# A change to a kernel

A Trainium2 kernel in Tile. Each change is traced through the code before it is run; then its result is given, and at the end why.

## The inputs

From the reference program:

~~~python
D_MODEL = 1024
BATCH = 1
SEQ = 512
DEPTH = 1
ATTN_HEADS = 8
ATTN_HEAD_DIM = 64
ATTN_WIDTH = ATTN_HEADS * ATTN_HEAD_DIM
KV_LATENT = 128
IDX_HEADS = 8
IDX_HEAD_DIM = 64
TOPK_MAX = 256
Q_BLOCK = 128
POOL_WINDOWS = (2, 4, 8, 16)
POOL_GROUP = 128
POOL_WIDTH = len(POOL_WINDOWS) * POOL_GROUP
N_EXPERTS = 32
TOP_K_EXPERTS = 4
D_FF = 1024
SWIGLU_LIMIT = 7.0
SWIGLU_ALPHA = 1.702
MOE_BLOCK = 128
DEEPNORM_ALPHA = (2.0 * DEPTH) ** 0.25
DEEPNORM_BETA = (8.0 * DEPTH) ** -0.25
LN_EPS = 1e-5
N_MOD = 6
IN_SIZES = (ATTN_WIDTH, KV_LATENT, IDX_HEADS * IDX_HEAD_DIM, IDX_HEAD_DIM, IDX_HEADS, POOL_WIDTH, 2 * D_MODEL)
IN_COLS = sum(IN_SIZES)
kernel_name = 'hybrid_dsa_pool_moe_deepnorm_block'
_drawn_inputs = setup_inputs
def setup_inputs(seed: int = 0) -> dict:
    key = jax.random.key(seed)
    ks = jax.random.split(key, 24)
    f32 = jnp.float32
    L, D, E, F, R = DEPTH, D_MODEL, N_EXPERTS, D_FF, KV_LATENT
    nrm = lambda k, shape, s: jax.random.normal(k, shape, f32) * s
    return {
        'x': nrm(ks[0], (BATCH, SEQ, D), 1.0),
        'c': nrm(ks[1], (BATCH, D), 1.0),
        'w_ada': nrm(ks[2], (L, D, N_MOD * D), 0.5 * D ** -0.5),
        'b_ada': nrm(ks[3], (L, N_MOD * D), 0.01),
        'w_in': nrm(ks[4], (L, D, IN_COLS), D ** -0.5),
        'kv_norm_g': 1.0 + nrm(ks[5], (L, R), 0.02),
        'w_uk': nrm(ks[6], (L, R, ATTN_HEADS, ATTN_HEAD_DIM), R ** -0.5),
        'w_uv': nrm(ks[7], (L, R, ATTN_HEADS, ATTN_HEAD_DIM), R ** -0.5),
        'w_pool_group': nrm(ks[8], (L, len(POOL_WINDOWS), POOL_GROUP, POOL_GROUP), POOL_GROUP ** -0.5),
        'pool_scale': 1.0 + nrm(ks[9], (L, POOL_WIDTH), 0.02),
        'w_branch_attn': nrm(ks[10], (L, ATTN_WIDTH, D), ATTN_WIDTH ** -0.5),
        'w_branch_pool': nrm(ks[11], (L, POOL_WIDTH, D), POOL_WIDTH ** -0.5),
        'w_out': nrm(ks[12], (L, D, D), D ** -0.5 * DEEPNORM_BETA),
        'ln1_g': 1.0 + nrm(ks[13], (L, D), 0.02),
        'ln1_b': nrm(ks[14], (L, D), 0.02),
        'w_router': nrm(ks[15], (L, D, E), D ** -0.5),
        'b_router': nrm(ks[16], (L, E), 0.01),
        'w_gate_up': nrm(ks[17], (L, E, D, 2 * F), D ** -0.5),
        'b_gate_up': nrm(ks[18], (L, E, 2 * F), 0.01),
        'w_down': nrm(ks[19], (L, E, F, D), F ** -0.5 * DEEPNORM_BETA),
        'b_down': nrm(ks[20], (L, E, D), 0.01),
        'ln2_g': 1.0 + nrm(ks[21], (L, D), 0.02),
        'ln2_b': nrm(ks[22], (L, D), 0.02),
    }
def setup_inputs(seed=0):
    import zlib
    import numpy as np
    out = dict(_drawn_inputs(seed))
    spreads = {}
    factors = {'b_ada': 5.966,
     'kv_norm_g': 34.57,
     'pool_scale': 119.619,
     'b_router': 22.889,
     'b_gate_up': 55.741,
     'b_down': 39.512,
     'ln2_g': 21.023,
     'ln2_b': 21.408}
    for name, (base, spread) in spreads.items():
        noise = np.random.default_rng([zlib.crc32(name.encode()), seed]).standard_normal(out[name].shape)
        drawn = base * np.exp(spread * noise) if base else spread * noise
        out[name] = __import__('jax').numpy.asarray(drawn.astype(out[name].dtype))
    for name, factor in factors.items():
        out[name] = (out[name] * factor).astype(out[name].dtype)
    return out
~~~

## The kernel

This version passes the check below. Parts that the changes do not touch are left out, as marked.

~~~python
# ... lines 1 to 5 stand in the diff
from concourse.masks import make_identity
from concourse._compat import with_exitstack
import concourse._compat as _compat
def _quiet(msg, *args, **kwargs):
    pass
_compat.warn_once_per_call_stack = _quiet
_compat.log.warn_once_per_call_stack = _quiet
bass.log.warn_once_per_call_stack = _quiet
F32 = mybir.dt.float32
FR = mybir.dt.float32r
# ... lines 16 to 18 left out
OP = mybir.AluOpType
AX = mybir.AxisListType
P = 128
S = 512
D = 1024
KD = D // P
NT = S // P
H = 8
HD = 64
R = 128
E = 32
FF = 1024
TOPK = 128
Q0, CK0, QI0, KI0, WI0, U0, G0 = 0, 512, 640, 1152, 1216, 1224, 1736
# ... lines 33 to 38 left out
SWI = 1.702
PAD = 16
NB = 4
# ... lines 42 to 47 stand in the diff
KINDS = "NNNNNNNNTNNTNNWWWWWWWWWWWWNNNNNN"
FIRST = 1
TRIPLE, WIDE, NARROW = (tuple(j for j in range(E) if KINDS[j] == kind) for kind in "TWN")
RANKED = tuple(range(FIRST)) + TRIPLE + WIDE + NARROW[FIRST:]
@with_exitstack
def tile_hybrid_block(ctx, tc, x, c, w_ada, b_ada, w_in, kv_norm_g, w_uk, w_uv, w_pool_group,
                      pool_scale, w_branch_attn, w_branch_pool, w_out, ln1_g, ln1_b, w_router,
                      b_router, w_gate_up, b_gate_up, w_down, b_down, ln2_g, ln2_b, out):
    nc = tc.nc
    x2, out2 = x[0], out[0]
    w_ada, w_in = w_ada[0], w_in[0]
    w_gate_up, b_gate_up, w_down, b_down = w_gate_up[0], b_gate_up[0], w_down[0], b_down[0]
    psum = ctx.enter_context(tc.tile_pool(name="psum", bufs=1, space=bass.MemoryType.PSUM))
    consts = ctx.enter_context(tc.tile_pool(name="consts", bufs=1))
# ... lines 62 to 68 stand in the diff
    def bank(tag, shape=None, dt=F32):
        bufs = {"a": 4, "b": 2, "c": 2}[tag]
        return psum.tile(shape or [P, 512], dt, name="ps_" + tag, tag=tag, bufs=bufs)
    def raw_tile(shape):
        return stream.tile(shape, F32, name="raw", tag="raw", bufs=RAW)
    def slot(shape, tag, dt=F32, bufs=1, name=None):
        pool = stream if tag in LASTING else ft_last if tag in LAST else ft
        return pool.tile(shape, dt, name=name or tag, tag=tag, bufs=bufs)
    def kept(shape, name, dt=F32, bufs=1):
        return keep.tile(shape, dt, name=name, tag=name, bufs=bufs)
    class Feed:
        def __init__(self):
            self.queue, self.tiles, self.inflight, self.marks, self.limit = [], {}, 0, set(), RAW - 1
        def add(self, key, load, ring=True, after=None):
            self.queue.append((key, load, ring, after))
        def pump(self):
            while self.queue:
                key, load, ring, after = self.queue[0]
                if (ring and self.inflight >= self.limit) or (after is not None and after not in self.marks):
                    return
                self.queue.pop(0)
                self.tiles[key] = load()
                self.inflight += ring
# ... lines 92 to 94 left out
        def mark(self, name):
            self.marks.add(name)
            self.pump()
    class Weights:
        def __init__(self, at):
            self.at = at
        def gate_up(self, rows):
            def load(w, k):
                nc.sync.dma_start(w, self.matrix(w_gate_up)[k * P:(k + 1) * P, :])
            return [lambda w, k=k: load(w, k) for k in rows]
# ... lines 105 to 123 left out
    def phases_of():
        order, late = [], None
        for j in range(E):
# ... lines 127 to 130 left out
            late = ("D", j)
# ... lines 132 to 136 left out
    class Stream:
        def __init__(self, sources, slots, early=()):
# ... lines 139 to 141 left out
        def load(self, more):
            for _ in range(more):
# ... lines 144 to 151 left out
                src, kind = self.sources.pop(0)
# ... lines 153 to 180 left out
        def next(self, ahead=AHEAD):
            if self.spent is not None:
                self.release(self.spent)
                self.spent = None
            while self.parts < ahead + 1 and self.unsplit():
                self.fetch()
            c = self.queue.pop(0)
            if not c["whole"]:
                self.parts -= 1
            if not c["done"]:
                self.spent = c
            return c
    def raw_slot(shape=(P, 2048), dt=F32, name="raw"):
        return raw_tile(list(shape))
# ... lines 195 to 197 left out
    part_tags, part_turn = {"w_hi": ("C0", "C1", "w_hi"), "w_lo": ("C3", "B2", "w_lo")}, {"w_hi": 0, "w_lo": 0}
# ... lines 199 to 202 left out
    early_slots = [slot_at(tag) for tag in EARLY + PARTS]
    feed, ada_feed = Feed(), Feed()
    ones = consts.tile([P, 1], F32, name="ones")
# ... lines 206 to 212 left out
    nc.scalar.dma_start(bada, b_ada.rearrange("b (n q) -> (b n) q", q=512))
    def loader(shape, *parts, tile_of=raw_tile, eng=nc.sync):
        def load():
            w = tile_of(shape)
            for view, src in parts:
                eng.dma_start(view(w), src)
            return w
        return load
    whole = lambda w: w
    w_in_v = w_in.rearrange("(k p) n -> p k n", p=P)
    wba = w_branch_attn[0].rearrange("(k p) n -> p k n", p=P)
    wbp = w_branch_pool[0].rearrange("(k p) n -> p k n", p=P)
# ... lines 225 to 259 stand in the diff
            for name, shape, tag, src in rows:
                small[name] = slot(shape, tag, name=name)
                nc.sync.dma_start(small[name], src)
        return load
    feed.add("small", small_loads(("kvg", [P, R], "kvg", kv_norm_g.to_broadcast([P, R])),
                                  ("wuk", [P, 512], "u", w_uk[0].rearrange("r h d -> r (h d)")),
                                  ("wpg", [P, 4, P], "wpg", w_pool_group[0].rearrange("g c d -> c g d"))),
             ring=False)
    add_cols(("q", 0), Q0)
    add_cols(("q", 1), Q0 + 256)
    add_cols(("u", 0), U0)
    add_cols(("u", 1), U0 + 256)
    for g in range(4):
        add_cols(("g", 4 + g), G0 + (4 + g) * 256)
        if g == 1:
            feed.add("late", small_loads(("wuv", [P, 512], "wpg", w_uv[0].rearrange("r h d -> r (h d)")),
                                         ("wrt", [P, KD, E], "condp", w_router[0].rearrange("(k p) e -> p k e", p=P)),
                                         ("brt", [P, E], "brt", b_router.to_broadcast([P, E]))),
                     ring=False, after="pooled")
        if g % 2 == 0:
            feed.add(("bp", g // 2), loader([P, 4, 512], (whole, wbp[:, :, g * 256:g * 256 + 512])))
    for g in range(4):
        add_cols(("g", g), G0 + g * 256)
    for g in range(2):
        feed.add(("ba", g), loader([P, 4, 512], (whole, wba[:, :, g * 512:(g + 1) * 512])))
    for g in range(4):
        feed.add(("wo", g), loader([P, KD, 256], (whole, wo[:, :, g * 256:(g + 1) * 256])))
    feed.limit = RAW
    feed.pump()
    feed.limit = RAW - 1
    ident = consts.tile([P, P], F32, name="ident")
    make_identity(nc, ident)
# ... lines 292 to 294 left out
    ident_b = consts.tile([P, P], BF, name="ident_b")
    nc.vector.tensor_copy(ident_b, ident)
    eps = consts.tile([P, 1], F32, name="eps")
# ... lines 298 to 303 left out
    before = slot([P, P], "before", BF)
    nc.vector.tensor_scalar(before, dist[:, S - P:], 0.0, None, op0=OP.is_gt)
    ones_b = consts.tile([P, P], BF, name="ones_b")
    nc.vector.memset(ones_b, 1.0)
    row = consts.tile([P, 1], F32, name="row")
    nc.gpsimd.iota(row, pattern=[[0, 1]], base=0, channel_multiplier=1, allow_small_or_imprecise_dtypes=True)
    tok_b = consts.tile([P, NT, 3], BF, name="tok_b")
# ... lines 311 to 314 left out
    slots = consts.tile([P, P], BF, name="slots")
    nc.vector.tensor_scalar(slots, dist[:, S - P:], row, 1.0, op0=OP.add, op1=OP.add)
    cols = consts.tile([P, 5], F32, name="cols")
    second_half, spare, tile_of_row, fixed, small_part = (cols[:, i:i + 1] for i in range(5))
    nc.vector.tensor_scalar(second_half, row, float(P // 2), None, op0=OP.is_ge)
    same_half = consts.tile([P, 2, P // 2], BF, name="same_half")
    for i in range(2):
        nc.vector.tensor_scalar(same_half[:, i], second_half.to_broadcast([P, P // 2]), float(i), None, op0=OP.is_equal)
    same_half = same_half.rearrange("p i s -> p (i s)")
    order_row = consts.tile([P, E], F32, name="order_row")
    for r, j in enumerate(RANKED):
        nc.gpsimd.memset(order_row[:, j:j + 1], float(r))
    aux = kept([P, NT, E, 6], "aux", BF)
    for t in range(NT):
        nc.vector.memset(aux[:, t, :, 0:1], float(t))
        nc.vector.tensor_copy(aux[:, t, :, 1:2], row.to_broadcast([P, E]).rearrange("p (e o) -> p e o", o=1))
    nc.vector.memset(aux[:, :, :, 2:3], 1.0)
    nc.vector.tensor_scalar(spare, row, float(S), None, op0=OP.add)
    exps = consts.tile([P, E], F32, name="exps")
    nc.gpsimd.iota(exps, pattern=[[1, E]], base=0, channel_multiplier=0, allow_small_or_imprecise_dtypes=True)
    pick_e = consts.tile([P, E], FR, name="pick_e")
    with nc.allow_low_precision("ones and zeros"):
        nc.vector.tensor_reduce(pick_e, ident.rearrange("p (i e) -> p e i", e=E), axis=AX.X, op=OP.add)
    row32 = consts.tile([P, 1], F32, name="row32")
# ... lines 339 to 341 left out
    in_tile = consts.tile([P, NT], F32, name="in_tile")
    for t in range(NT):
        nc.vector.tensor_scalar(in_tile[:, t:t + 1], tile_of_row, float(t), None, op0=OP.is_equal)
    nc.vector.scalar_tensor_tensor(small_part, in_tile[:, 1:2], -1.0, in_tile[:, 3:4], op0=OP.mult, op1=OP.subtract)
    nc.vector.tensor_scalar(fixed, row32, float(FIRST), float(S * E * 2), op0=OP.is_lt, op1=OP.mult)
    pick8 = consts.tile([72, 8], F32, name="pick8")
    nc.vector.tensor_reduce(pick8, ident[0:72, 0:72].rearrange("p (i b) -> p b i", b=8), axis=AX.X, op=OP.add)
    acc_rows = dram.tile([S + P, D], F32, name="acc_rows")
    mod_parts = dram.tile([8, 8, 512], F32, name="mod_parts")
    h2_rows = dram.tile([S, D], F32, name="h2_rows")
    ps = bank("c")
    nc.tensor.transpose(ps[:, 0:12], cp, ident[0:12, 0:12])
    bps = bank("b", [P, 4, 12])
    for j in range(4):
        nc.tensor.transpose(bps[:, j, :], bada[:, j * P:(j + 1) * P], ident[0:12, 0:12])
    cpT = consts.tile([P, 12], F32, name="cpT")
    nc.scalar.copy(cpT, ps[:, 0:12])
    bcol = slot([P, 4, 12], "bcol")
    nc.scalar.copy(bcol, bps)
    cond = slot([P, 8], "cond")
    nc.scalar.activation(cond, cpT[:, 0:8], AF.Sigmoid)
    nc.vector.tensor_mul(cond, cond, cpT[:, 0:8])
# ... lines 364 to 371 stand in the diff
    h_lo = [slot([P, 4, S], f"A{i + 2}", FR, name="h_lo") for i in range(2)]
    def hh(k):
        return h_hi[k // 4][:, k % 4, :]
    def hl(k):
# ... lines 376 to 385 stand in the diff
                else:
# ... lines 387 to 411 stand in the diff
        eng.tensor_sub(pair[:, 1], view, pair[:, 0].bitcast(F32))
        return pair
    def split_ki(raw, view, width):
        return split(raw, view, width, nc.gpsimd)
    units = [("ki", split_ki, whole, HD + H, True)]
    def add_units(key, n=2):
        for j in range(n):
            units.append((key, split, lambda w, j=j: w[:, :, j * P:(j + 1) * P], P, j == n - 1))
    def add_wide(key, j):
        units.append((key, split, lambda w: w[:, :, j * 256:(j + 1) * 256], 256, j == 1))
    for g in range(2):
        add_units(("qi", g))
    units.append(("ckv", split, whole, R, True))
# ... lines 425 to 435 left out
    pairs = []
    def one_pair():
        key, f, view, width, last = units.pop(0)
        raw = feed.tiles[key]
        if width == 256:
            v = view(raw)
            pair = slot([P, 2, 4, 256], next(wp_tags), FR, name="wp")
            nc.scalar.activation(pair[:, 0], v, AF.Copy)
            nc.vector.tensor_sub(pair[:, 1], v, pair[:, 0].bitcast(F32))
        else:
            pair = f(raw, view(raw) if view else None, width)
        if last:
            feed.done()
        pairs.append(pair)
    def fill_pairs():
        while len(pairs) < 3 and units:
            one_pair()
# ... lines 453 to 508 stand in the diff
    nc.vector.tensor_add(dsel[0], dsel[0], dist[:, S - P:])
    relu = slot([P, 2, S], "relu")
    def score_pair(b, j):
        n, dm = (b + 1) * P, dsel[b]
        ps = [bank("b") for _ in range(2)]
        for i in range(2):
            hp = slice(i * HD, (i + 1) * HD)
            nc.tensor.matmul(ps[i][:, 0:n], qiT[hp, j, b * P:(b + 1) * P], kiT[hp, 0:n],
# ... lines 517 to 538 left out
    def drain(budget):
        cost = 0.0
        if pair_q:
            b, j = pair_q.pop(0)
# ... lines 543 to 545 left out
        while top_q and cost < budget:
            cost += top_round(*top_q.pop(0))
    BUDGET, STEP_BUDGET = 3.6, 3.0
    kiT = slot([P, S], "kiT")
    wiT = slot([HD + H, S], "pooled", name="wiT")
    qiT = slot([P, 4, S], "C1", name="qiT")
    nc.scalar.copy(kiT[0:HD], firsts[0][0:HD])
# ... lines 553 to 561 stand in the diff
    wi = slot([P, NT, H], "wi")
    ckv = slot([P, NT, R], "ckv")
# ... lines 564 to 570 stand in the diff
    nc.vector.tensor_copy(wi, ps)
    pair_q.extend((b, j) for b in (3, 2, 1) for j in range(4))
    def normal_ckv():
        ps = bank("c", [P, NT, R])
        for t in range(NT):
            nc.tensor.transpose(ps[:, t, :], ckvT[:, t * P:(t + 1) * P], ident)
        for t in range(NT):
            nc.scalar.activation(sq, ps[:, t, :], AF.Square, accum_out=ssum[:, t:t + 1])
        nc.vector.tensor_scalar(ssum, ssum, 1.0 / R, EPS, op0=OP.mult, op1=OP.add)
        nc.scalar.activation(ssum, ssum, AF.Sqrt)
        nc.vector.reciprocal(ssum, ssum)
        for t in range(NT):
            nc.vector.scalar_tensor_tensor(ckv[:, t, :], ps[:, t, :], ssum[:, t:t + 1], small["kvg"],
                                           op0=OP.mult, op1=OP.mult)
    qT = slot([P, 4, S], "C0", name="qT")
    wukT = slot([P, 4, P], "bada", name="wukT")
    for j in range(4):
# ... lines 588 to 594 stand in the diff
                nc.tensor.transpose(ps[:, t * P:(t + 1) * P], ckv[:, t, :], ident)
            nc.scalar.copy(ckvT, ps)
        if j == 2:
            ps = bank("c")
# ... lines 599 to 606 stand in the diff
    nc.gpsimd.memset(up[:, 0:PAD], 0.0)
    nc.gpsimd.memset(us[:, :, 0:PAD], 0.0)
    def pool_window(g, ps):
        win = 2 << g
        nc.scalar.copy(up[:, PAD:], ps)
        cur, step, i = up, 1, 0
        while step < win:
# ... lines 614 to 616 left out
        pooled = slot([P, S], "pooled")
        cnt = slot([P, 16], "cnt")
        nc.vector.scalar_tensor_tensor(pooled, cur[:, PAD:], 1.0 / win, up[:, PAD:], op0=OP.mult, op1=OP.subtract)
# ... lines 620 to 622 left out
        nc.vector.tensor_sub(pooled[:, 0:16], cnt, up[:, PAD:PAD + 16])
        return g, pooled
    def pool_linear(g, pooled):
        o = bank("c")
        nc.tensor.matmul(o, small["wpg"][:, g, :], pooled, start=True, stop=True)
        sc = cpT[:, 8 + g:9 + g]
        nc.scalar.activation(yp[0][:, g, :], o, AF.Copy, scale=sc)
        nc.vector.scalar_tensor_tensor(yp[1][:, g, :], o, sc, yp[0][:, g, :].bitcast(F32),
                                       op0=OP.mult, op1=OP.subtract)
    late = None
    for g in range(4):
        ps = proj()
# ... lines 635 to 642 stand in the diff
    yb = [slot([P, 4, S], f"B{2 + i}", name="yb") for i in range(2)]
    def branch(w, i, v):
        ps = bank("a")
        cs = slice(i * P, (i + 1) * P)
        for k in range(4):
            nc.tensor.matmul(ps, w[:, 0, k, cs], v[0][:, k, :], start=(k == 0), stop=False)
            nc.tensor.matmul(ps, w[:, 0, k, cs], v[1][:, k, :], start=False, stop=False)
            nc.tensor.matmul(ps, w[:, 1, k, cs], v[0][:, k, :], start=False, stop=(k == 3))
        return ps
    for g in range(4):
        for i in range(2):
            n = 2 * g + i
            nc.scalar.activation(yb[n // 4][:, n % 4, :], proj(), AF.Sigmoid)
            if late:
# ... lines 657 to 662 stand in the diff
            n = 2 * g + i
            v = yb[n // 4][:, n % 4, :]
            nc.vector.tensor_mul(v, branch(w, i, yp), v)
            drain(0.6)
    def selected(b):
        while any(v[0] == b for v in pair_q + top_q):
            drain(0.1)
    ga = [slot([P, 4, S], tag, name="ga") for tag in ("C3", "D1")]
    def ga_tile(n):
        nc.scalar.copy(ga[n // 4][:, n % 4, :], proj())
    ya_raw = slot([P, 4, S], "C1", name="ya_raw")
    units_at = [(b, g) for b in (3, 0, 2, 1) for g in range(2)]
    ql = [slot([P, 4, P], tag, name="ql") for tag in ("kiT", "pooled")]
# ... lines 676 to 678 left out
    def queries(b):
        qs = slice(b * P, (b + 1) * P)
        for i in range(2):
            hp = slice(i * HD, (i + 1) * HD)
# ... lines 683 to 685 left out
            (nc.scalar.copy if i else nc.vector.tensor_copy)(ql[i], ps)
    def logits(u):
# ... lines 688 to 692 left out
        for i in range(4):
            h = 4 * g + i
            ps = bank("a")
            nc.tensor.matmul(ps[:, 0:n], ql[h % 2][:, h // 2, :], ckvT[:, 0:n], start=True, stop=True)
# ... lines 697 to 699 left out
    def exponentials(u):
        lg, mx, sm = state[u]
        n = (units_at[u][0] + 1) * P
        nc.vector.tensor_reduce(mx, lg[:, :, 0:n], axis=AX.X, op=OP.max, negate=True)
        for i in range(4):
            nc.scalar.activation(lg[:, i, 0:n], lg[:, i, 0:n], AF.Exp, bias=mx[:, i:i + 1],
                                 accum_out=sm[:, i:i + 1])
    def weights(u):
        b, g = units_at[u]
        n = (b + 1) * P
        lg, _, sm = state[u]
# ... lines 711 to 713 left out
    def outputs(u):
# ... lines 715 to 717 left out
        def turn(s):
            ps = bank("c")
            for i in range(4):
                nc.tensor.transpose(ps[:, i * P:(i + 1) * P], lg[:, i, s * P:(s + 1) * P], ident)
            (nc.vector.tensor_copy if s % 2 else nc.scalar.copy)(pT[:, s % 2], ps)
        turn(0)
        for s in range(b + 1):
            if s < b:
                turn(s + 1)
            nc.tensor.matmul(o_ps, ckv[:, s, :], pT[:, s % 2], start=(s == 0), stop=(s == b))
        nc.scalar.copy(oT[:, u % 2], o_ps)
    def values(u):
        b, g = units_at[u]
        ps = bank("b", [P, 2, P])
        for i in range(4):
            h = 4 * g + i
            nc.tensor.matmul(ps[(h % 2) * HD:(h % 2 + 1) * HD, i // 2, :], small["wuv"][:, h * HD:(h + 1) * HD],
                             oT[:, u % 2, i * P:(i + 1) * P], start=True, stop=True)
        nc.scalar.copy(ya_raw[:, 2 * g:2 * g + 2, b * P:(b + 1) * P], ps)
    def later_rows(v):
        nc.sync.dma_start(v[0:64], mod_parts.rearrange("i b q -> (i b) q"))
        nc.sync.dma_start(v[64:72], b_ada[:, 2 * D:].rearrange("b (n q) -> (b n) q", q=512))
        return v
    def mod_row(rows, r):
        ps = bank("c")
        nc.tensor.matmul(ps, pick8[:, r:r + 1].to_broadcast([72, P]), rows, start=True, stop=True)
        return ps
    queries(3)
    selected(3)
    logits(0)
    exponentials(0)
    ga_tile(0)
    for u in range(1, 8):
# ... lines 751 to 756 left out
        exponentials(u)
        if u < 7:
            ga_tile(u)
        values(u - 1)
        drain(STEP_BUDGET)
    prows = later_rows(slot([72, 512], "dsel3", name="prows"))
    weights(7)
    outputs(7)
    values(7)
    ga_tile(7)
    ya = [slot([P, 4, S], f"B{i}", FR, name="ya") for i in range(2)]
    for o in range(2):
        v = ya_raw[:, 2 * o:2 * o + 2, :]
        nc.scalar.activation(ya[0][:, 2 * o:2 * o + 2, :], v, AF.Copy)
# ... lines 771 to 773 left out
    a2, b2 = (slot([P, D], tag, name=name) for tag, name in (("usum", "a2"), ("relu", "b2")))
    g1 = [slot([P, 512], tag, name="gate1") for tag in ("u", "ckvT")]
    nc.gpsimd.dma_start(a2, ln1_g.to_broadcast([P, D]))
    nc.gpsimd.dma_start(b2, ln1_b.to_broadcast([P, D]))
    ln1_cols = slot([P, 2, KD], "inv_n", name="ln1_cols")
    for i, v in enumerate((ln1_g, ln1_b)):
        nc.gpsimd.dma_start(ln1_cols[:, i], v.rearrange("o (k p) -> p (o k)", p=P))
    a1 = [slot([P, 512], tag, name="a1") for tag in ("dist", "wpg")]
    b1 = [slot([P, 512], tag, name="b1") for tag in ("ckv", "bada")]
    for o in range(2):
        for v, src in ((a1[o], ln1_g), (b1[o], ln1_b)):
            nc.sync.dma_start(v, src[:, o * 512:(o + 1) * 512].to_broadcast([P, 512]))
    def residual(t, *engines):
        for o, eng in zip(range(2), engines or (nc.gpsimd, nc.gpsimd)):
            v = x_t[t][:, o * 512:(o + 1) * 512]
            eng.tensor_mul(v, v, a1[o])
            eng.tensor_add(v, v, b1[o])
    def keep_rows(t):
        nc.gpsimd.dma_start(acc_rows[t * P:(t + 1) * P, :], x_t[t])
    def fill_rows(r):
        cs = slice((r % 2) * 512, (r % 2 + 1) * 512)
        ps = mod_row(prows, r)
        if r < 2:
            nc.scalar.copy(g1[r], ps)
        elif r < 4:
            nc.vector.tensor_add(b2[:, cs], b2[:, cs], ps)
        else:
            nc.vector.scalar_tensor_tensor(a2[:, cs], ps, 1.0, a2[:, cs], op0=OP.add, op1=OP.mult)
# ... lines 802 to 820 left out
        ps = branch(w, n % 2, ya)
# ... lines 822 to 863 left out
    def router_weights():
        ps = bank("b", [P, 4, 8])
        for k in range(4):
            nc.tensor.matmul(ps[:, k], prows[:, k * P:(k + 1) * P], pick8, start=True, stop=True)
        cols = slot([P, 2, KD], "cnt", name="rt_cols")
        shift, scale = (ps[:, :, r:r + 2].rearrange("p k h -> p h k") for r in (2, 4))
# ... lines 870 to 875 left out
            nc.vector.tensor_tensor(w_rt[i], small["wrt"], cols[:, i].rearrange("p (k o) -> p k o", o=1).to_broadcast(
                [P, KD, E]), op=OP.mult)
        ps = bank("b", [P, 2, KD * E])
# ... lines 879 to 882 left out
        nc.vector.tensor_add(rt_rows[:, 1], rt_rows[:, 1], small["brt"])
    def turn_v(t, h):
        ps = bank("c", [P, 4, P])
# ... lines 886 to 889 left out
        ps = bank("b", [P, E])
# ... lines 891 to 903 left out
    def expert_in(t):
        for o in range(2):
            cs = slice(o * 512, (o + 1) * 512)
            eng = nc.vector if o == 0 or t == NT - 1 else nc.gpsimd
# ... lines 908 to 911 left out
    def mix_out(t, g):
        ps, (hi, lo), ts = bank("a", [P, 256]), wop[g], slice(t * P, (t + 1) * P)
# ... lines 914 to 918 left out
        cs, o, half = slice(g * 256, (g + 1) * 256), g // 2, slice((g % 2) * 256, (g % 2 + 1) * 256)
# ... lines 920 to 926 left out
        nc.scalar.activation(x_t[t], x_t[t], AF.Identity, scale=rs[t][:, 0:1], bias=rs[t][:, 1:2])
# ... lines 928 to 965 left out
    def mt(shape, tag, dt=F32, bufs=1, name=None):
        return (mp if tag in AT_ONCE else mp_rest).tile(shape, dt, name=name or tag, tag=tag, bufs=bufs)
# ... lines 968 to 992 left out
        at = [i for i in range(len(flags) + 1) if (i > 0 and flags[i - 1]) != (i < len(flags) and flags[i])]
# ... lines 994 to 1038 left out
    def half_T(src, pair, i):
        ps = []
# ... lines 1041 to 1044 left out
        def parts():
            ks = slice(4 * i, 4 * i + 4)
# ... lines 1047 to 1057 left out
    def turned(xg, narrow=False, second=False):
        if narrow:
            xT = mt([P, 4, P], "xT2") if second else mt([P, 4, P], "xT", bufs=2)
# ... lines 1061 to 1063 left out
    def three(ps, a, k, w, n, first, last):
        hi, lo = w["hi"], w["lo"]
        for j in range(4 // n):
            for part, m in ((1, hi), (0, hi), (0, lo)):
                for i in range(n):
                    cs = slice((j * n + i) * 512, (j * n + i + 1) * 512)
                    nc.tensor.matmul(ps[i], a[:, part, k + j, :], m[:, cs], start=first and j == 0 and part == 1,
                                     stop=last and j == 4 // n - 1 and m is lo)
    def both_halves(ps, a, k, w, n, first, last):
        for j in range(4 // (2 * n)):
            c, kk = (k + j) // 4, (k + j) % 4
            for i in range(n):
                for h in range(2):
                    cs = slice((2 * (j * n + i) + h) * 512, (2 * (j * n + i) + h + 1) * 512)
# ... lines 1078 to 1085 left out
    def add_bias(outs, sel, first):
        for out, h, col in outs:
            rows = slice(0, P) if h is None else slice(h * 2 * E, (h + 1) * 2 * E)
            nc.tensor.matmul(out, sel if h is None else sel[rows].to_broadcast([2 * E, P]), bias[rows, col:col + 512],
                             start=first, stop=not first)
    def bias_gu(ps, narrow=False):
# ... lines 1092 to 1094 left out
    def bias_dn(ps, narrow=False):
# ... lines 1096 to 1114 left out
    def swiglu(ps, eng=nc.gpsimd):
# ... lines 1116 to 1131 left out
        for ps, w in zip(pss, wide):
# ... lines 1133 to 1138 left out
    def finish_down(pss, gts, wrs):
        for ps, gt, wr in zip(pss, gts, wrs):
# ... lines 1141 to 1145 left out
            else:
                for h in range(2):
                    rows = slice(h * 64, (h + 1) * 64)
# ... lines 1149 to 1157 left out
    bias, bias_in = mt([P, FF + 512], "bias", FR), mt([P, FF + 512], "aT", name="bias_in")
    def load_bias():
        for r in range(4):
            rows, h = slice(r * E, (r + 1) * E), r // 2
# ... lines 1162 to 1166 left out
        nc.vector.scalar_tensor_tensor(bias, bias.bitcast(F32), small_part, bias_in, op0=OP.mult, op1=OP.add)
    over = {}
    def counts():
        ps = bank("c", [P, E + 1])
# ... lines 1171 to 1184 left out
        nc.vector.scalar_tensor_tensor(scr, key, kc, ones.to_broadcast([P, E]), op0=OP.is_gt, op1=OP.mult,
                                       accum_out=rk)
# ... lines 1187 to 1194 left out
        ps = bank("c", [P, E])
# ... lines 1196 to 1208 left out
        ps = bank("c", [P, 2, P])
        for i in range(2):
            nc.tensor.matmul(ps[:, i], moe["turned"][i], moe["mat"], start=True, stop=True)
# ... lines 1212 to 1216 left out
    def overflow():
# ... lines 1218 to 1231 left out
        src, step = 1, 1
        while step < E:
# ... lines 1234 to 1236 left out
            src, step = dst, step * 2
# ... lines 1238 to 1274 left out
    ps = bank("c", [P, 1, 3])
# ... lines 1276 to 1296 left out
    xT, steps = turned(xg, True)
# ... lines 1298 to 1300 left out
    def first_gates():
        ps = bank("c", [P, 1, 3])
        read(oh0, lambda t: aux[:, t, 0, 3:6], ps[:, 0, :])
        v = mt([P, 1, 3], "sl_v0")
        nc.vector.tensor_copy(v, ps)
        lists[0] = rd0, wr0, gates_of(v, "0")
    prows, gate2 = later_rows(mt([72, 512], "y", bufs=2, name="prows")), mt([P, D], "gate2")
    def second_gate():
        for i in range(2):
            nc.scalar.copy(gate2[:, i * 512:(i + 1) * 512], mod_row(prows, 6 + i))
    hooks = {ph: {} for ph in phases + [("S", j) for j in range(FIRST)]}
    def hook(ph, k, f):
        hooks[ph].setdefault(k, []).append(f)
    first_unit = {j: units.index((j, 0)) for j in range(E)}
    gathered, xTs, acts, aTs = {}, {(0, 0): xT}, {}, {}
    more_units = list(range(1, len(units)))
    def gather():
        while more_units and len(gathered) < 2 and more_units[0] in lists:
            u = more_units.pop(0)
            gathered[u] = tokens(lists[u][0], is_narrow(units[u]))
    def turn_steps(unit):
        fs, narrow = [], is_narrow(unit)
        def begin():
            xTs[unit], steps = turned(gathered.pop(units.index(unit)), narrow, unit[1] > 0)
            fs.extend(steps)
            fs.pop(0)()
        return [begin] + [lambda: fs.pop(0)() for _ in range(1 if narrow else 3)]
    def act_steps(unit):
        fs, narrow = [], is_narrow(unit)
        def begin():
# ... lines 1331 to 1333 left out
            fs.pop(0)()
        return [begin] + [lambda: fs.pop(0)() for _ in range(1 if narrow else 3)]
    def spread(ph, ks, steps):
        for i, f in enumerate(steps):
            hook(ph, ks[i * len(ks) // len(steps)], f)
    for i, (kind, j) in enumerate(phases):
# ... lines 1340 to 1358 left out
        at = max(j - 3, 0)
# ... lines 1360 to 1374 left out
        ps = bank("c", [P, NT, P], BF)
# ... lines 1376 to 1379 left out
    for ph in phases:
# ... lines 1381 to 1391 left out
        _, wr, gt = zip(*[lists[units.index(u)] for u in us])
# ... lines 1393 to 1410 left out
    for h in range(2):
        rows = slice(h * 64, (h + 1) * 64)
# ... lines 1413 to 1417 left out
    def add_last(t, ps):
        for i in range(2):
            rows = slice(i * 64, (i + 1) * 64)
# ... lines 1421 to 1426 left out
    def normal(t, ps, spread):
        rs = scale_of(*spread)
        for i in range(2):
            cs = slice(i * 512, (i + 1) * 512)
            nc.scalar.activation(ys[t][:, cs], ps[i], AF.Identity, scale=rs[:, 0:1], bias=rs[:, 1:2])
    def finished(t, scaler, adder):
        for i, mul, add in zip(range(2), scaler, adder):
            cs = slice(i * 512, (i + 1) * 512)
# ... lines 1435 to 1438 left out
        ps = [[bank(tag) for _ in range(2)] for tag in ("a", "c", "a", "b")]
# ... lines 1440 to 1464 left out
    with tc.For_i(0, n_more, 1):
# ... lines 1466 to 1471 left out
        xT, steps = turned(tokens(lists["l"][0]))
        for f in steps:
            f()
        _, wr, gt = lists["l"]
        ps = [bank("a") for _ in range(4)]
# ... lines 1477 to 1481 left out
        ps = [bank("b") for _ in range(2)]
# ... lines 1483 to 1491 left out
def kernel(**inputs):
# ... lines 1493 to 1497 left out
    for name in _INS:
        a = np.ascontiguousarray(inputs[name])
        arrays[f"in_{name}_dram"] = a
        args.append(nc.dram_tensor(f"in_{name}_dram", a.shape, mybir.dt.from_np(a.dtype),
                                   kind="ExternalInput").ap())
    for i, (shape, dtype) in enumerate(_OUTS):
        args.append(nc.dram_tensor(f"out_{i}_dram", shape, mybir.dt.from_np(np.dtype(dtype)),
# ... lines 1505 to 1509 left out
~~~

## The check

Each version is built for the chip and then run in the instruction-level simulator with its race detector on. The run must end, and the outputs must be finite and agree with the reference within bounds. A version can fail by a data race, a semaphore race, a deadlock, NaN or inf, wrong values, a read of memory that it has not written, or a refusal by the build. The simulator fills memory that was never written with NaN and refuses most reads of bytes that still belong to an earlier tile. Tile gives a tile its slot at its first write; tiles of one tag take their slots in the order in which the code first writes them, while other ready work may be reordered; a deadlock over slots is found when the kernel is built.

## Change 1, to the kernel above

~~~diff
--- before.py
+++ after.py
@@ -1,5 +1,5 @@
 from contextlib import ExitStack
-from itertools import cycle
+from itertools import chain, cycle
 import concourse.bass as bass
 import concourse.tile as tile
 from concourse import mybir
@@ -42,6 +42,7 @@
 RAW, AHEAD = 4, 2
 EARLY, LATE = ("C0", "C1", "C3", "B2"), ("A0", "A1", "A2", "A3")
 PARTS = ("w_hi", "w_lo")
+FIRST_PAIRS = ("C3", "D1", "B2")
 LASTING = EARLY + LATE + PARTS
 AT_ONCE = ("bias", "aT", "p_two", "p_all", "x_le", "p_cnt", "p_kc", "p_rank", "x_scr", "p_pick", "sl_v0", "sl_rd0", "sl_un", "sl_wr0", "xg", "p_mat", "perm_i")
 LAST = ("wp", "usum", "relu", "dist", "wpg", "ckv", "bada")
@@ -62,7 +63,7 @@
     stream = ctx.enter_context(tc.tile_pool(name="stream", bufs=1))
     dram = ctx.enter_context(tc.tile_pool(name="dram", bufs=1, space=bass.MemoryType.DRAM))
     keep = ctx.enter_context(tc.tile_pool(name="keep", bufs=1))
-    front, wp_tags = ExitStack(), cycle(("wp",) + PARTS)
+    front, wp_tags = ExitStack(), chain(("wp",) + PARTS + FIRST_PAIRS, cycle(("wp",) + PARTS))
     ft = front.enter_context(tc.tile_pool(name="front", bufs=1))
     ft_last = front.enter_context(tc.tile_pool(name="front_last", bufs=1))
     ctx.enter_context(tc.manual_schedule())
@@ -225,35 +226,33 @@
     wo = w_out[0].rearrange("(k p) n -> p k n", p=P)
     def ada_src(n, k):
         return w_ada[k * P:(k + 1) * P, n * 2048:(n + 1) * 2048]
-    w_ada_v = w_ada[:, 0:2048].rearrange("(k p) (i o n) -> p k i o n", p=P, i=2, o=2)
+    w_ada_v = w_ada[:, 0:2048].rearrange("(k p) (i o n) -> p k i o n", p=P, i=2, o=4)
     def add_ada1(o):
-        for q in range(4):
-            feed.add(("ada1", o, q), loader([P, 2, 2, 512], *[
-                (lambda w, i=i: w[:, :, i], w_ada_v[:, 2 * q:2 * q + 2, i, o, :]) for i in range(2)]))
+        for q in range(2):
+            feed.add(("ada1", o, q), loader([P, 4, 2, 256], *[
+                (lambda w, i=i: w[:, :, i], w_ada_v[:, 4 * q:4 * q + 4, i, o, :]) for i in range(2)]))
     x_two = [kept([P, 2, D], f"x_{o}") for o in range(2)]
     x_t = [x_two[t // 2][:, t % 2] for t in range(NT)]
-    def load_x():
-        for t in range(NT):
-            nc.sync.dma_start(x_t[t], x2[t * P:(t + 1) * P, :])
-    ADA_SLOTS = ("C3", "D1", "B2", "B3")
+    def load_x(o):
+        cs = slice(o * 256, (o + 1) * 256)
+        for i in range(2):
+            nc.sync.dma_start(x_two[i][:, :, cs], x2[2 * i * P:(2 * i + 2) * P, cs].rearrange("(t p) n -> p t n", p=P))
+    ADA_SLOTS, ADA_AFTER = ("X", "Y", "X", "Y", "X", "X", "X", "X"), (-1, -1, 0, 1, 2, 4, 5, 6)
     def add_ada(g):
-        for j in range(4):
-            ada_feed.add(("ada2", g, j), loader([P, 2048], (whole, ada_src(1 + g // 2, 4 * (g % 2) + j)),
-                                            tile_of=lambda sh, j=j: slot(sh, ADA_SLOTS[j], name="ada2"),
-                                                eng=nc.gpsimd if g else nc.sync),
-                     ring=False, after=("ada2", g - 1))
-    for g in range(4):
+        for j in range(2):
+            ada_feed.add(("ada2", g, j), loader([P, 2048], (whole, ada_src(1 + g // 4, 2 * (g % 4) + j)), tile_of=lambda sh, tag={
+                "X": ("C3", "D1"), "Y": ("B2", "B3")}[ADA_SLOTS[g]][j]: slot(sh, tag, name="ada2"), eng=nc.gpsimd),
+                     ring=False, after=("ada2", ADA_AFTER[g]))
+    for g in range(8):
         add_ada(g)
     def add_cols(key, col, width=256):
         feed.add(key, loader([P, KD, width], (whole, w_in_v[:, :, col:col + width])))
-    add_ada1(0)
-    feed.add("x", load_x, ring=False)
     add_cols("ki", KI0, HD + H)
-    add_cols(("qi", 0), QI0)
-    add_ada1(1)
-    feed.add("ada2", lambda: ada_feed.mark(("ada2", -1)), ring=False)
-    add_cols(("qi", 1), QI0 + 256)
-    add_cols("ckv", CK0, R)
+    for o, cols in enumerate(((("qi", 0), QI0), (("qi", 1), QI0 + 256), ("ckv", CK0, R), None)):
+        feed.add(("x", o), lambda o=o: load_x(o), ring=False)
+        add_ada1(o)
+        if cols:
+            add_cols(*cols)
     small = {}
     def small_loads(*rows):
         def load():
@@ -364,8 +363,8 @@
     condp = slot([P, 8, 32], "condp")
     nc.vector.memset(condp, 0.0)
     nc.vector.tensor_copy(condp[:, :, 0], cond)
-    acc = slot([P, 2, 2, 512], "C0", name="acc")
-    mod1 = slot([P, 2, 2, 4], "mod1")
+    acc = slot([P, 4, 2, 256], "C0", name="acc")
+    mod1 = slot([P, 4, 2, 2], "mod1")
     xT = slot([P, 4, S], "B1", name="xT")
     hv = slot([P, 4, S], "B0", name="hv")
     h_hi = [slot([P, 4, S], f"A{i}", FR, name="h_hi") for i in range(2)]
@@ -376,10 +375,10 @@
         return h_lo[k // 4][:, k % 4, :]
     def ada_sums(o):
         v = acc[:, o].rearrange("p i n -> p (i n)")
-        for q in range(4):
+        for q in range(2):
             w = feed.tiles["ada1", o, q]
-            for i in range(2):
-                k = 2 * q + i
+            for i in range(4):
+                k = 4 * q + i
                 wk = w[:, i].rearrange("p i n -> p (i n)")
                 if k == 0:
                     nc.vector.tensor_scalar(v, wk, cond[:, 0:1], None, op0=OP.mult)
@@ -387,25 +386,23 @@
                     nc.vector.scalar_tensor_tensor(v, wk, cond[:, k:k + 1], v, op0=OP.mult, op1=OP.add)
             feed.done()
     def ada_columns(o):
-        ps = bank("b", [P, 2, 4])
-        for i in range(2):
-            for j in range(4):
+        ps = bank("c", [P, 2, 2])
+        for i in range(2):
+            for j in range(2):
                 nc.tensor.matmul(ps[:, i, j:j + 1], acc[:, o, i, j * P:(j + 1) * P], ones, start=True, stop=True)
-        m = mod1[:, o]
-        nc.vector.tensor_add(m, ps, bcol[:, :, o:4:2].rearrange("p j i -> p i j"))
+        m, js = mod1[:, o], slice(2 * (o % 2), 2 * (o % 2) + 2)
+        nc.vector.tensor_add(m, ps, bcol[:, js, o // 2:4:2].rearrange("p j i -> p i j"))
         nc.vector.tensor_scalar(m[:, 1], m[:, 1], 1.0, None, op0=OP.add)
     def turn_x(k):
         ps = bank("c")
         for t in range(NT):
             nc.tensor.transpose(ps[:, t * P:(t + 1) * P], x_t[t][:, k * P:(k + 1) * P], ident)
-        return ps
-    def modulate(k, src):
-        o, j = k // 4, k % 4
-        nc.vector.tensor_scalar(hv[:, j, :], src, mod1[:, o, 1, j:j + 1], mod1[:, o, 0, j:j + 1],
-                                op0=OP.mult, op1=OP.add)
-        nc.scalar.activation(hh(k), hv[:, j, :], AF.Copy)
-    def modulate_rest(k, eng):
-        eng.tensor_sub(hl(k), hv[:, k % 4, :], hh(k).bitcast(F32))
+        nc.scalar.copy(xT[:, k % 4, :], ps)
+    def modulate(k):
+        m, src = mod1[:, k // 2, :, k % 2:k % 2 + 1], xT[:, k % 4, :]
+        nc.scalar.activation(hh(k), src, AF.Identity, scale=m[:, 1], bias=m[:, 0])
+        nc.vector.tensor_scalar(hv[:, k % 4, :], src, m[:, 1], m[:, 0], op0=OP.mult, op1=OP.add)
+        nc.gpsimd.tensor_sub(hl(k), hv[:, k % 4, :], hh(k).bitcast(F32))
     def split(raw, view, width, eng=nc.vector):
         pair = slot([P, 2, KD, width], next(wp_tags), FR, name="wp")
         nc.scalar.activation(pair[:, 0], view, AF.Copy)
@@ -453,56 +450,48 @@
     def next_pair():
         fill_pairs()
         return pairs.pop(0)
-    def proj_half(ps, w, o):
-        for k in range(4 * o, 4 * o + 4):
+    def proj_part(ps, w, ks):
+        for k in ks:
             nc.tensor.matmul(ps, w[:, 0, k, :], hh(k), start=(k == 0), stop=False)
             nc.tensor.matmul(ps, w[:, 0, k, :], hl(k), start=False, stop=False)
             nc.tensor.matmul(ps, w[:, 1, k, :], hh(k), start=False, stop=(k == KD - 1))
     def proj():
         w = next_pair()
         ps = bank("a")
-        for o in range(2):
-            proj_half(ps, w, o)
+        proj_part(ps, w, range(KD))
         return ps
-    ada_sums(0)
-    ada_columns(0)
-    turned = [turn_x(k) for k in range(2)]
+    firsts = [bank(tag) for tag in "aaaabb"]
+    outs = [firsts[0][0:HD + H]] + firsts[1:]
     one_pair()
-    for k in range(4):
-        modulate(k, turned[k])
-        if k < 2:
-            turned.append(turn_x(k + 2))
-        modulate_rest(k, nc.gpsimd)
-    one_pair()
-    one_pair()
-    firsts = [bank("a") for _ in range(3)]
-    outs = [firsts[0][0:HD + H], firsts[1], firsts[2]]
-    for i in range(3):
-        proj_half(outs[i], pairs[i], 0)
-    for k in range(4, 8):
-        nc.scalar.copy(xT[:, k - 4, :], turn_x(k))
-    ada_sums(1)
-    ada_columns(1)
-    for k in range(4, 8):
-        modulate(k, xT[:, k - 4, :])
-        if k > 4:
-            modulate_rest(k - 1, nc.vector if k % 2 else nc.gpsimd)
-    modulate_rest(7, nc.gpsimd)
-    for i in range(3):
-        proj_half(outs[i], pairs.pop(0), 1)
-    def ada_group(g):
-        n, o = g // 2, g % 2
+    begun = [0] * 6
+    for o in range(4):
+        for k in (2 * o, 2 * o + 1):
+            turn_x(k)
+        ada_sums(o)
+        ada_columns(o)
+        for k in (2 * o, 2 * o + 1):
+            modulate(k)
+        while len(pairs) < min(3 + 2 * o, 6):
+            one_pair()
+        for i, w in enumerate(pairs):
+            proj_part(outs[i], w, range(begun[i], 2 * o + 2))
+            begun[i] = 2 * o + 2
+    pairs.clear()
+    ada_feed.mark(("ada2", -1))
+    def ada_group():
+        g = next(ada_groups)
         ps = [bank(tag) for tag in ("a", "a", "c", "c")]
         for b in range(4):
-            for j in range(4):
-                nc.tensor.matmul(ps[b][32 * j:32 * j + 32, :], condp[:, 4 * o + j, :],
+            for j in range(2):
+                nc.tensor.matmul(ps[b][32 * j:32 * j + 32, :], condp[:, 2 * (g % 4) + j, :],
                                  ada_feed.tiles["ada2", g, j][:, b * 512:(b + 1) * 512],
                                  start=True, stop=True)
         ada_feed.mark(("ada2", g))
         part = raw_tile([P, 4, 512])
         for b in range(4):
-            nc.scalar.copy(part[:, b, :], ps[b])
-        nc.scalar.dma_start(mod_parts[4 * o:4 * o + 4, 4 * n:4 * n + 4, :], part[::32])
+            nc.scalar.copy(part[0:64, b, :], ps[b][0:64])
+        nc.scalar.dma_start(mod_parts[2 * (g % 4):2 * (g % 4) + 2, 4 * (g // 4):4 * (g // 4) + 4, :], part[0:64:32])
+    ada_groups = iter(range(8))
     pair_q, top_q = [], []
     dsel = [slot([P, (b + 1) * P], f"dsel{b}") for b in range(NT)]
     nc.vector.tensor_scalar(dsel[0], dist[:, S - P:], 0.0, -BIG, op0=OP.is_gt, op1=OP.mult)
@@ -553,9 +542,7 @@
     nc.scalar.mul(wiT[HD:], firsts[0][HD:HD + H], H ** -0.5)
     nc.scalar.dma_start(kiT[HD:], kiT[0:HD])
     for j in range(4):
-        nc.scalar.mul(qiT[:, j, :], firsts[1 + j] if j < 2 else proj(), HD ** -0.5)
-        if j == 2:
-            ada_group(0)
+        nc.scalar.mul(qiT[:, j, :], firsts[1 + j], HD ** -0.5)
     zero = slot([P, D], "usum", name="zero")
     nc.vector.memset(zero, 0.0)
     nc.gpsimd.dma_start(acc_rows[S:, :], zero)
@@ -564,7 +551,7 @@
     ckvT = slot([P, S], "ckvT")
     ssum = slot([P, NT], "ssum")
     sq = hv[:, 0, 0:R]
-    nc.scalar.copy(ckvT, proj())
+    nc.scalar.copy(ckvT, firsts[5])
     ps = bank("b", [P, NT, H])
     for t in range(NT):
         nc.tensor.transpose(ps[:, t, :], wiT[HD:, t * P:(t + 1) * P], ident[HD:HD + H, HD:HD + H])
@@ -588,7 +575,6 @@
         nc.scalar.copy(qT[:, j, :], proj())
         if j == 0:
             normal_ckv()
-            ada_group(1)
         if j == 1:
             ps = bank("c")
             for t in range(NT):
@@ -599,8 +585,8 @@
             for i in range(4):
                 nc.tensor.transpose(ps[:, i * P:(i + 1) * P], small["wuk"][:, i * P:(i + 1) * P], ident)
             nc.scalar.mul(wukT, ps.rearrange("p (j r) -> p j r", j=4), HD ** -0.5)
-        if j == 3:
-            ada_group(2)
+        if j % 2:
+            ada_group()
         drain(BUDGET)
     yp = [slot([P, 4, S], tag, FR, name="yp") for tag in ("B0", "B1")]
     up, us = slot([P, PAD + S], "u"), slot([P, 2, PAD + S], "usum")
@@ -635,8 +621,8 @@
         if late:
             pool_linear(*late)
         late = pool_window(g, ps)
-        if g == 2:
-            ada_group(3)
+        if g % 2 == 0:
+            ada_group()
         drain(1.5)
     feed.limit = RAW
     feed.pump()
@@ -657,6 +643,8 @@
                 pool_linear(*late)
                 feed.mark("pooled")
                 late = None
+            if i == 0:
+                ada_group()
             drain(2.6)
         w = next_pair()
         for i in range(2):
~~~

### Trace

1. Hunks in order.
- Imports and `FIRST_PAIRS`: `wp_tags` yields wp, w_hi, w_lo, C3, D1, B2, then cycles over the first three.
- Loads: `ada1` is cut in quarters (o=4, two raw tiles each), `load_x(o)` takes 256 columns, and `ada2` becomes 8 groups of two tiles on slot pairs X (C3, D1) and Y (B2, B3) through the gpsimd queue. The feed order is new.
- `acc` is [P,4,2,256] in C0 and `mod1` is [P,4,2,2].
- `ada_sums`, `ada_columns`, `turn_x` and `modulate` are recut. Columns use a "c" bank.
- Six first projections accumulate in four "a" and two "b" banks.
- `ada_group()` draws from `iter(range(8))`, fills rows 0 to 63 of a raw tile, and writes `mod_parts`.
- Calls move to q j=1,3, pool g=0,2, and the first inner trip of each of the four gate trips (`if i == 0: ada_group()`).

2. Are the quarter indices right? Column i·1024 + o·256 + j·128 + p lies in bias row n = 2i + o//2, block 2(o%2)+j. The code reads `bcol[:, js, o // 2:4:2]`. At o=0 that is blocks 0,1 of rows 0,2. At o=3 it is blocks 2,3 of rows 1,3. Both match. `modulate(k)` uses `mod1[:, k // 2, :, k % 2:...]`, so k=7 reads quarter 3, column 1. The weight view gives k = 4q+i, 0 to 7. Indices close.

3. Is x loaded before it is transposed, and do the raw tiles come in consumption order? Ring order is ki, ada 0 (two), qi0, ada 1 (two), qi1, ada 2 (two), ckv, ada 3 (two). Consumption is `one_pair()` for ki, two ada tiles, two qi0 units, two ada tiles, two qi1 units, two ada tiles, ckv, two ada tiles. That is the same order. The first pump at limit 4 issues ki, x0, ada(0,0), ada(0,1), qi0 and x1. Before o=2, seven tiles are done, so ten are issued and x3 follows ckv. Every `turn_x` has its columns written by an earlier DMA.

4. Do the six open groups collide in PSUM? They occupy separate banks (a×4, b×2), so one group's `start=(k == 0)` cannot clear another's bits. The Trainium skill's PSUM page states that the clear covers only the output's bank and its quadrants. `begun` gives firsts[5] range(0,6) at o=2 and range(6,8) at o=3. `turn_x` and `ada_columns` use only "c". The next "b" tile, for `wi`, comes after firsts[4] and firsts[5] are copied out. No collision.

5. Do the pairs fit? [2,8,128] in four bytes is 8192 bytes, as is [4,512]. Pairs in C3, D1 and B2 are last read at o=3, and `ada_feed.mark(("ada2", -1))` follows. That order is sound.

6. Do the ada2 slots turn over before reuse? Group 2 follows mark 0, group 3 mark 1, group 4 mark 2, and 5 to 7 follow 4 to 6. Y is last read at group 3 (pool g=2), before `yb` takes B2. X is last read by group 7 at the final gate trip, before `ga` takes C3. Count of calls: 2+2+4 = 8. Rows 0 and 32 of `part` are written before the `0:64:32` DMA. All of this closes.

7. What other tiles does `ada_group` need at its late positions? It reads `condp[:, 2 * (g % 4) + j, :]`, and "condp" is also the tag of `("wrt", [P, KD, E], "condp", ...)`, added with `after="pooled"`. The mark is issued in the first inner gate trip: `pool_linear(*late)`, `feed.mark("pooled")`, `late = None`, then `if i == 0: ada_group()`. So the wrt DMA is issued before groups 4 to 7 read the old `condp`. The tag has bufs=1, so wrt's first write waits for group 7's matmuls. It sits on `nc.sync`, and g6, bp1 and g7 are queued on `nc.sync` behind it, since "late" was added just after ("g",5). Group 6 stands in gate trip g=2 behind `proj()` of the g6 columns, on the in-order PE. The ring is: wrt DMA → group 7 → proj(g6) → g6 DMA → wrt DMA. In the old code the last group ran at pool g=2, before the mark.

8. Does the raw ring have room for `part`? `RAW` is 4. Formerly every `ada_group` ran while `feed.limit` was RAW-1, so one raw slot stayed free. `feed.limit = RAW; feed.pump()` stands after the pool loop, and four calls now follow it. At the first, `mark("pooled")` pumps until `self.inflight >= 4`, with g6, bp1, g7 and more still queued. All four raw slots then belong to fed tiles whose `split` reads come later in the code. `part = raw_tile([P, 4, 512])` is the fifth. Its ACT copy waits for a raw release, which needs a later `pair[:, 0]` activation on the same ACT queue. The skill's PSUM page gives ScalarE a strict FIFO queue, so in code order this is a second cycle.

9. Could reordering break the rings? `tc.manual_schedule()` is entered, and the code guards such reuse with marks, which points to issue in code order. If the builder moved the later sync loads ahead of wrt and the splits ahead of `part`, the rings could open. The printed lines do not order it so, which leaves some doubt.

10. Weighing: arithmetic, indices, bank use and pair slots close. Two waits in the gate loop run backwards: wrt into `condp` ahead of its last readers, and a fifth raw tile while the feed holds four. Neither gives wrong bytes, because the slot wait protects the old tile. Both stop progress. The forecast is a slot deadlock found at the build.

Verdict before the run: it deadlocks (chance of passing: 10 in 100).

### Result

The version deadlocked.

~~~text
DeadlockException: Deadlock detected!
Tile wrt_1143 (needed by I-1144, InstDMACopy from kernel.py::261) is waiting for a slot of tag 'condp' of pool 'front' (bufs=1); all of that tag's slots are held by condp_218.
Tile ps_b_1216 (needed by I-1218, InstMatmult from kernel.py::505) is waiting for a slot of tag 'b' of pool 'psum' (bufs=2); all of that tag's slots are held by ps_b_1173, ps_b_1174.
Tile ada2_1323 (needed by I-1324, InstDMACopy from kernel.py::219) is waiting for a slot of tag 'C3' of pool 'stream' (bufs=1); all of that tag's slots are held by ada2_1163.
If the tiles on a line above must be live at the same time, raise bufs= for their tag or give some of them another tag.
  line 1494, in kernel: with tile.TileContext(nc) as tc:
~~~

## Trying a fix

Step 7 found it: wrt_1143 waits for condp_218, with ps_b_1216 and ada2_1323 stalled downstream. Step 8's raw shortage lies behind it. The repair tried here loads wrt after group 7 and keeps the fourth raw slot free until then; the wrt row moves behind all gate columns, because g6 is needed sooner.

~~~diff
--- before.py
+++ after.py
@@ -273,5 +273,4 @@
         if g == 1:
             feed.add("late", small_loads(("wuv", [P, 512], "wpg", w_uv[0].rearrange("r h d -> r (h d)")),
-                                         ("wrt", [P, KD, E], "condp", w_router[0].rearrange("(k p) e -> p k e", p=P)),
                                          ("brt", [P, E], "brt", b_router.to_broadcast([P, E]))),
                      ring=False, after="pooled")
@@ -280,4 +279,6 @@
     for g in range(4):
         add_cols(("g", g), G0 + g * 256)
+    feed.add("router", small_loads(("wrt", [P, KD, E], "condp", w_router[0].rearrange("(k p) e -> p k e", p=P))),
+             ring=False, after="ada_done")
     for g in range(2):
         feed.add(("ba", g), loader([P, 4, 512], (whole, wba[:, :, g * 512:(g + 1) * 512])))
@@ -625,6 +626,4 @@
             ada_group()
         drain(1.5)
-    feed.limit = RAW
-    feed.pump()
     yb = [slot([P, 4, S], f"B{2 + i}", name="yb") for i in range(2)]
     def branch(w, i, v):
@@ -653,4 +652,6 @@
             nc.vector.tensor_mul(v, branch(w, i, yp), v)
             drain(0.6)
+    feed.limit = RAW
+    feed.mark("ada_done")
     def selected(b):
         while any(v[0] == b for v in pair_q + top_q):
~~~

The wrt DMA now follows the last read of condp, so g6, bp1 and g7 no longer stand behind it. A limit of RAW - 1 leaves three fed tiles plus part in four raw slots, each waiting only for earlier reads. The new entry stands before ba, behind all gate columns, so no gate pair lacks its tile. No space is added. What remains is a left-out user of these tags or a race in the recut loads, which the deadlock hid. Chance of passing: 77 in 100.

The patched version passed the check.

The run confirms that the two edits together clear the deadlock; neither was run alone, and the patched version was not run on a chip. The patch cures the fault for the check and keeps all eight groups. It gives up the early load of `wrt` and the fourth fed raw tile during the gate loop. That no gate pair lacks its tile rested on left-out unit lines. `wuv` and `brt` keep their place.

## Why change 1 failed

The deciding rule, from the code and the slot rules above: with bufs=1, a tag's next write must not be issued ahead of the old tile's last reads when those reads depend on work behind that write. Before the change the last group ran at pool g == 2, ahead of `feed.mark("pooled")` and of `feed.limit = RAW`.

The raw ring has a rule of its own. Tiles of one tag are first written in code order, so `part` also waits for fed raw tiles added before it, even where a slot is free. Such loads stood behind `wrt` on `nc.sync`, which likely explains why no line of the message names raw. Freed of that wait, `part` would still need a slot that only a later `split` on the same ACT queue releases, unless the feed leaves one open.

On a chip. The build stops while the instructions are being ordered, so no program exists and nothing reaches a chip.

The trace in hindsight. Step 7 decided it, and step 9's doubt is settled: the build did not reorder its way out. PE stopped at a "b" matmul, earlier than the g6 projection that step 7 used to close its ring; that projection's place rested on left-out unit lines. The likely link is the `part` copy on ACT, held by raw write order behind the blocked loads. The shortage in step 8 has no line in the message. The patched version mends both places at once, so the run does not show whether the shortage alone would deadlock.

To carry over. When later calls of a helper are moved past a feed mark, check whether that mark releases a load into a bufs=1 tag the helper still reads, which loads queue behind it on the same engine, and whether the feed's limit still leaves a slot for the helper's own tile.
